# A change to a kernel

A Trainium2 kernel in raw Bass. Each change is traced through the code before it is run; then its result is given, and at the end why.

## The inputs

From the reference program:

~~~python
D_MODEL = 1024
BATCH = 1
SEQ = 2048
DEPTH = 1
CHUNK = 64
N_META = 16
D_MIX = 2 * D_MODEL
SB_WIDTH = D_MIX // 2
SB_HEAD_DIM = 64
SB_HEADS = SB_WIDTH // SB_HEAD_DIM
SB_QBLOCK = 128
SSD_WIDTH = D_MIX - SB_WIDTH
SSD_HEAD_DIM = 64
SSD_HEADS = SSD_WIDTH // SSD_HEAD_DIM
SSD_GROUPS = 2
SSD_HEADS_PER_GROUP = SSD_HEADS // SSD_GROUPS
SSD_STATE = 128
SSD_CONV = 4
SSD_XBC = SSD_WIDTH + 2 * SSD_GROUPS * SSD_STATE
IN_WIDTHS = (SB_WIDTH, SB_WIDTH, SB_WIDTH, SB_WIDTH, SSD_WIDTH, SSD_XBC, SSD_HEADS)
D_IN = sum(IN_WIDTHS)
EPS = 1e-5
DT_MIN = 1e-3
DT_MAX = 1e-1
kernel_name = "hybrid_stickbreak_ssd_block"
_drawn_inputs = setup_inputs
def setup_inputs(seed: int = 0) -> dict:
    key = jax.random.key(seed)
    ks = jax.random.split(key, 13)
    nrm = jax.random.normal
    x = nrm(ks[0], (BATCH, SEQ, D_MODEL), jnp.float32)
    meta_tokens = nrm(ks[1], (N_META, D_MODEL), jnp.float32)
    norm_w = 1.0 + 0.02 * nrm(ks[2], (DEPTH, D_MODEL), jnp.float32)
    w_in = nrm(ks[3], (DEPTH, D_MODEL, D_IN), jnp.float32) * D_MODEL ** -0.5
    conv_w = nrm(ks[4], (DEPTH, SSD_CONV, SSD_XBC), jnp.float32) * SSD_CONV ** -0.5
    conv_b = 0.02 * nrm(ks[5], (DEPTH, SSD_XBC), jnp.float32)
    dt0 = jnp.exp(jax.random.uniform(ks[6], (DEPTH, SSD_HEADS), jnp.float32,
                                     minval=math.log(DT_MIN), maxval=math.log(DT_MAX)))
    dt_bias = dt0 + jnp.log(-jnp.expm1(-dt0))
    a_log = jnp.log(jax.random.uniform(ks[7], (DEPTH, SSD_HEADS), jnp.float32, minval=1.0, maxval=16.0))
    d_skip = 1.0 + 0.1 * nrm(ks[8], (DEPTH, SSD_HEADS), jnp.float32)
    sb_norm_w = 1.0 + 0.02 * nrm(ks[9], (DEPTH, SB_WIDTH), jnp.float32)
    ssd_norm_w = 1.0 + 0.02 * nrm(ks[10], (DEPTH, SSD_WIDTH), jnp.float32)
    w_out = nrm(ks[11], (DEPTH, D_MIX, D_MODEL), jnp.float32) * D_MIX ** -0.5
    final_norm_w = 1.0 + 0.02 * nrm(ks[12], (D_MODEL,), jnp.float32)
    return {"x": x, "meta_tokens": meta_tokens, "norm_w": norm_w, "w_in": w_in,
            "conv_w": conv_w, "conv_b": conv_b, "dt_bias": dt_bias, "a_log": a_log,
            "d_skip": d_skip, "sb_norm_w": sb_norm_w, "ssd_norm_w": ssd_norm_w,
            "w_out": w_out, "final_norm_w": final_norm_w}
def setup_inputs(seed=0):
    import zlib
    import numpy as np
    out = dict(_drawn_inputs(seed))
    spreads = {}
    factors = {'meta_tokens': 2.964,
     'conv_b': 3.799,
     'sb_norm_w': 5.717,
     'ssd_norm_w': 5.745,
     'final_norm_w': 2.892}
    for name, (base, spread) in spreads.items():
        noise = np.random.default_rng([zlib.crc32(name.encode()), seed]).standard_normal(out[name].shape)
        drawn = base * np.exp(spread * noise) if base else spread * noise
        out[name] = jnp.asarray(drawn.astype(out[name].dtype))
    for name, factor in factors.items():
        out[name] = (out[name] * factor).astype(out[name].dtype)
    return out
~~~

## The kernel

This version passes the check below. Parts that the changes do not touch are left out, as marked.

~~~python
from contextlib import ExitStack
import concourse.bass as bass
from concourse import mybir
ALU = mybir.AluOpType
ACT = mybir.ActivationFunctionType
F32 = mybir.dt.float32
F32R = mybir.dt.float32r
BF16 = mybir.dt.bfloat16
P = 128
D = 1024
KB = D // P
SEQ = 2048
META = 16
T = META + SEQ
NT = SEQ // P
W = 512
NW = SEQ // W
HEAD = 64
HEADS = 16
PAIRS = HEADS // 2
STATE = 128
GROUPS = 2
HPG = HEADS // GROUPS
SPANS = 2 * HPG + 2
CONV = 4
XBC = D + 2 * GROUPS * STATE
XB = XBC // P
EPS = 1e-5
START = 4
MB = 2 * KB
Q_SCALE = HEAD ** -0.5
NEVER = -(2.0 ** 100)
class Memory:
    past = []
    def __init__(self, nc, ctx, at_once=False):
        self.nc, self.ctx, self.semaphores, self.at_once = nc, ctx, [], at_once
        ctx.callback(self.leave)
    def start(self):
        nc = self.nc
        engines = (nc.sync, nc.gpsimd, nc.scalar, nc.vector, nc.tensor)
        for n, sem in enumerate(self.semaphores):
            engines[n % len(engines)].sem_inc(sem, START)
        Memory.clear(nc)
    def leave(self):
        Memory.past.extend(self.semaphores)
        if self.at_once:
            Memory.clear(self.nc)
# ... lines 48 to 53 left out
    def sbuf(self, name, shape, dt=F32):
        return self.ctx.enter_context(self.nc.sbuf_tensor(name, shape, dt))
    def psum(self, name, shape, dt=F32):
        return self.ctx.enter_context(self.nc.psum_tensor(name, shape, dt))
    def sem(self, name):
        self.semaphores.append(self.nc.alloc_semaphore(name))
        return self.semaphores[-1]
    def sems(self, name, n):
        return [self.sem(f"{name}_{i}") for i in range(n)]
    def adopt(self, early):
        self.semaphores.extend(early.semaphores)
class Early:
    def __init__(self, nc, ctx):
        self.nc, self.ctx, self.semaphores = nc, ctx, []
    def sbuf(self, name, shape, dt=F32):
        return self.ctx.enter_context(self.nc.sbuf_tensor(name, shape, dt))
    def sem(self, name):
        self.semaphores.append(self.nc.alloc_semaphore(name))
# ... lines 72 to 77 stand in the diff
    def __init__(self, nc, ctx, norm_w, w_dt, dt_rows):
        self.norm_w, self.w_dt, self.dt_rows = norm_w, w_dt, dt_rows
        def sbuf(name, shape, dt=F32):
            return ctx.enter_context(nc.sbuf_tensor(name, shape, dt))
        self.half = sbuf("f_half", [P, 2, KB, W])
        self.meta_u = sbuf("f_meta_u", [P, KB, 2 * META])
        self.ident = sbuf("f_ident", [P, P])
        self.fold = sbuf("f_fold", [P, META])
        self.nw = sbuf("f_nw", [P, KB])
        self.power = sbuf("f_power", [P, 1])
        self.wd = sbuf("f_wd", [P, KB, 2 * META])
        self.dt_bias = sbuf("f_dt_bias", [P, HEADS])
        self.rate = sbuf("f_rate", [P, HEADS])
def front_stage(nc, x, meta, w_pairs, conv_wb, front, dt_tok, scratch):
# ... lines 92 to 100 left out
    UNITS = len(KIND)
# ... lines 102 to 105 left out
    RING, OUTS = 4, 8
    HALF = W
    TILE = META + W
    LEAD = CONV
# ... lines 110 to 142 left out
    def place(n, c):
        return ORDER[kind(n)].index(c)
# ... lines 145 to 159 left out
    def conv_steps():
        done, count = {}, 0
# ... lines 162 to 170 left out
    with ExitStack() as ctx:
        m_ = Memory(nc, ctx, at_once=True)
        half, meta_u, ident, fold, nw, power, wd = (front.half, front.meta_u, front.ident, front.fold, front.nw,
# ... lines 174 to 184 left out
        ring = m_.sbuf("f_out", [P, OUTS * TILE])
# ... lines 186 to 201 left out
        w_loaded = m_.sems("f_w_loaded", 2)
# ... lines 203 to 213 left out
        stored = m_.sems("f_stored", OUTS)
        side_first, side_kept, side_second, side_out = (m_.sem(f"f_side_{n}") for n in ("first", "kept", "second", "out"))
# ... lines 216 to 226 left out
        FIRST_TILES = NT // 2 + 1
        LAST = FIRST_TILES - 1
# ... lines 229 to 298 left out
        def values(n):
# ... lines 300 to 303 left out
        def _(sp):
# ... lines 305 to 314 left out
            def store(n, c):
# ... lines 316 to 325 left out
                first = t0 + (META - lead if name in ("k", "conv") else 0)
# ... lines 327 to 367 left out
        def _(pe):
# ... lines 369 to 378 left out
            def multiply(m):
                n, i = divmod(m, PRODUCTS)
                p, first = n // UNITS, n % UNITS == 0
# ... lines 382 to 396 left out
                hi, lo = l_hi[m % RING], l_lo[m % RING]
# ... lines 398 to 465 left out
            def turn_values(n, c):
# ... lines 467 to 476 left out
                raw = out_tile(n, c, "raw")
# ... lines 478 to 579 left out
                nc.scalar.copy(out_tile(n, 0, "raw")[:, 0:W], bank_x[:, :]).then_inc(v_raw, 1)
# ... lines 581 to 749 left out
        def _(dve):
# ... lines 751 to 757 left out
            def spare_sums(p, i, ks=range(KH)):
                for k in ks:
# ... lines 760 to 762 left out
                    if i == 1:
                        dve.wait_ge(first_weighed, START + (FIRST_TILES if k >= 2 else 8))
                        first, second = b, a
                    elif i == 2 and p:
                        await_right_sum(dve, p, 1, k)
                        dve.wait_ge(act_out, finished(LAST_CONV, CONV_ORDER[-1]))
                        first, second = d, right_source(p, 1, k)
                    elif i == 2:
                        await_right_low(dve, p, 1, k)
                        first, second = d, to
                    elif i == 4:
                        await_right_sum(dve, p, 1, k)
                        dve.wait_ge(side_first, START + 2)
                        first, second = d, b
                    else:
                        await_right_low(dve, p, 2, k)
                        first, second = c, to
# ... lines 780 to 784 left out
                    return out_tile(n, c, "raw")[:, 0:W]
# ... lines 786 to 819 left out
            def tap_step(out, shifted, blk, tap):
# ... lines 821 to 823 left out
                else:
                    dve.wait_ge(conv_step, START + conv_count[0])
                    done = nc.vector.scalar_tensor_tensor(out=out, in0=shifted, scalar=taps[:, blk, tap:tap + 1],
# ... lines 827 to 829 left out
            def convolve(n, c, part):
# ... lines 831 to 834 left out
                if part == 0:
# ... lines 836 to 845 left out
                    if meta_here(n, c % 2):
                        for tap in range(CONV):
                            first = LEAD - CONV + 1 + tap
# ... lines 849 to 866 left out
            def finish_side(n):
                dve.wait_ge(side_second, START + SIDE_AT[n] + 1)
                if SIDE[n] == "dt":
                    done = nc.vector.tensor_tensor(dt_tok[:, DT_TILE[n]:DT_TILE[n] + 4, 0, :],
                                                   side[:, 0:4 * HEADS].rearrange("p (t h) -> p t h", h=HEADS),
                                                   front.dt_bias[:, :].unsqueeze(1).to_broadcast([P, 4, HEADS]), ALU.add)
                elif SIDE[n] == "dt meta":
                    done = nc.vector.tensor_tensor(dt_tok[0:META, 0, 0, :], side[0:META, 0:HEADS],
# ... lines 875 to 1054 left out
class ScanEarly(Early):
    def __init__(self, nc, ctx, scratch, d_cols):
        super().__init__(nc, ctx)
        self.scratch, self.d_cols = scratch, d_cols
        self.upper, self.later = self.sbuf("s_upper", [P, P]), self.sbuf("s_later", [P, P])
        self.ones, self.ident = self.sbuf("s_ones", [P, P]), self.sbuf("s_ident", [P, P])
        self.d_col = self.sbuf("s_d_col", [P, KB])
        self.xc = [self.sbuf(f"s_xc{s}", [P, XB, P]) for s in range(2)]
        self.zt = [self.sbuf(f"s_zt{s}", [P, KB, P]) for s in range(2)]
        self.sums = self.sbuf("s_sums", [P, 3, NT, HEADS])
        self.lag = [self.sbuf(f"s_lag{s}", [P, GROUPS, P], F32R) for s in range(2)]
        self.rise = [self.sbuf(f"s_rise{s}", [P, GROUPS, HPG, P], F32R) for s in range(2)]
        self.rise_loaded = self.sems("s_rise_loaded", 2)
        self.d_loaded, self.filled, self.made = self.sem("d_loaded"), self.sem("s_filled"), self.sem("s_made")
        self.x_loaded, self.bc_loaded, self.zt_loaded = (self.sems(f"{n}_loaded", 2) for n in ("x", "bc", "zt"))
# ... lines 1070 to 1086 left out
    def constants(self, pool):
        nc = self.nc
        for tile in (self.upper, self.later):
            nc.gpsimd.memset(tile[:, :], 1.0).then_inc(self.filled, 1)
        nc.gpsimd.memset(self.ident[:, :], 0.0).then_inc(self.filled, 1)
        nc.gpsimd.memset(self.ones[:, :], 1.0).then_inc(self.made, 1)
        pool.wait_ge(self.filled, START + 3)
        nc.gpsimd.affine_select(out=self.upper[:, :], in_=self.upper[:, :], compare_op=ALU.is_ge, fill=0.0, base=0,
                                pattern=[[1, P]], channel_multiplier=-1).then_inc(self.made, 1)
        nc.gpsimd.affine_select(out=self.later[:, :], in_=self.later[:, :], compare_op=ALU.is_gt, fill=0.0, base=0,
                                pattern=[[-1, P]], channel_multiplier=1).then_inc(self.made, 1)
        nc.gpsimd.affine_select(out=self.ident[:, :], in_=self.ident[:, :], compare_op=ALU.not_equal, fill=1.0,
                                base=0, pattern=[[-1, P]], channel_multiplier=1).then_inc(self.made, 1)
def scan_stage(nc, scratch, dt_tok, state, scan, attention):
    with ExitStack() as ctx:
# ... lines 1102 to 1104 left out
        upper, later, ones, ident, d_col, xc, zt = (scan.upper, scan.later, scan.ones, scan.ident, scan.d_col, scan.xc,
# ... lines 1106 to 1118 left out
        pseg = m.psum("s_pseg", [P, HPG, P])
        pyo, pyd, pst = m.psum("s_pyo", [P, W]), m.psum("s_pyd", [P, W]), m.psum("s_pst", [P, W])
        def per_unit(name):
            return [m.sems(f"{name}{s}", GROUPS) for s in range(2)]
        first_xc = m.sbuf("s0_xc", [P, KB + GROUPS, META])
        first_b = m.sbuf("s0_b", [META, GROUPS, STATE])
        first_decay = m.sbuf("s0_decay", [META, HEADS])
# ... lines 1126 to 1132 stand in the diff
        first_loaded, first_turned, first_decay_ready, first_b_ready = (m.sem(f"s0_{n}") for n in (
            "loaded", "turned", "decay_ready", "b_ready"))
        first_xdt_ready, first_xde_ready, first_summed, first_state = (m.sem(f"s0_{n}") for n in (
            "xdt_ready", "xde_ready", "summed", "state"))
        d_loaded, made, x_loaded, bc_loaded, zt_loaded = scan.d_loaded, scan.made, scan.x_loaded, scan.bc_loaded, scan.zt_loaded
        bc_ready, b_ready, cbm_ready = m.sems("bc_ready", 2), m.sems("b_ready", 2), m.sems("cbm_ready", 2)
# ... lines 1139 to 1144 left out
        stored = m.sems("s_stored", GROUPS)
        m.start()
        block = ctx.enter_context(nc.Block())
        PAIRS_OF_CHUNKS = NT // 2
# ... lines 1149 to 1162 left out
        def pipeline(eng, *stages):
            EACH = 2 * GROUPS
            LAST = PAIRS_OF_CHUNKS - 1
# ... lines 1166 to 1179 left out
        def _(sp):
            def store(s, g, i):
                sp.wait_ge(gated_ready[s][g], i + 1 + START)
                sp.dma_start(scratch["mixed"][KB + g * GB:KB + (g + 1) * GB, :, bass.ds(i * (2 * P) + s * P, P)]
                             .rearrange("b p t -> p b t"), gated[g][:, :, :]).then_inc(stored[g], 16)
# ... lines 1185 to 1227 left out
        def _(pool):
# ... lines 1229 to 1243 left out
            def fade(s, g, i):
                hs = slice(g * HPG, (g + 1) * HPG)
                pool.wait_ge(off_done[s][g], i + 1 + START)
                own = state[:, g, :].rearrange("p (h c) -> p h c", h=HPG)
# ... lines 1248 to 1261 left out
        def _(pe):
# ... lines 1263 to 1286 left out
            def front(s, g, i):
# ... lines 1288 to 1297 left out
                ps, pg, count = before(s, g, i)
# ... lines 1299 to 1318 left out
            def multiply(s, g, i):
                ps, pg, count = before(s, g, i)
# ... lines 1321 to 1368 left out
        def _(dve):
# ... lines 1370 to 1373 left out
            for b, of in enumerate((pyo[:, 0:P], px[:, 0, :])):
                dve.wait_ge(cum_high, START + b + 1)
                nc.vector.tensor_tensor(by_step[1][b][:, :], of, by_step[0][b][:, :].bitcast(F32),
                                        ALU.subtract).then_inc(cum_low, 1)
# ... lines 1378 to 1391 left out
            dve.wait_ge(made, START + 4)
# ... lines 1393 to 1426 left out
def attention_units():
    units = []
    for c in range(NW):
        units += [(c, c, qi) for qi in (0, 1, 2, None, 3)]
        for k in range(c - 1, -1, -1):
# ... lines 1432 to 1444 stand in the diff
        self.ident16 = self.sbuf("a_ident16", [P, P], BF16)
        self.since = [self.sbuf(f"a_since{one}", [P, P], BF16) for one in range(2)]
        self.zeroed, self.made = self.sem("a_zeroed"), self.sem("a_made")
        self.k_loaded = [self.sems(f"k_loaded{slot}", 2) for slot in range(2)]
        self.v_loaded = self.sems("v_loaded", 2)
        self.q_loaded, self.gate_loaded = self.sems("q_loaded", 2), self.sems("gate_loaded", 2)
    def load_keys(self, sp, pair, part):
        slot = pair % 2
        t0, t1 = ((0, W + META), (W + META, T))[part]
        for tile, name in ((self.k_high, "k_hi"), (self.k_low, "k_lo")):
            sp.dma_start(tile[slot][:, t0:t1].bitcast(F32),
                         self.scratch[name][pair, :, t0:t1]).then_inc(self.k_loaded[slot][part], 16)
    def load_values(self, sp, pair):
# ... lines 1458 to 1460 left out
        sp.dma_start(self.v[slot][0:META, NT, :],
                     self.scratch["v"][SEQ:T, pair * P:(pair + 1) * P]).then_inc(self.v_loaded[slot], 16)
    def load_queries(self, sp, ch):
        pair, c, r = ch // NW, ch % NW, ch % 2
        for tile, name in ((self.q_high, "q_hi"), (self.q_low, "q_lo")):
            sp.dma_start(tile[r][:, :].bitcast(F32),
                         self.scratch[name][pair, :, c * W:(c + 1) * W]).then_inc(self.q_loaded[r], 16)
    def load_gate(self, sp, ch):
        pair, c, r = ch // NW, ch % NW, ch % 2
        sp.dma_start(self.gate[r][:, :], self.scratch["gate"][pair, :, c * W:(c + 1) * W]).then_inc(self.gate_loaded[r], 16)
    def constants(self, pool):
        nc = self.nc
        for tile in (self.ident, self.ident16, *self.since):
            nc.gpsimd.memset(tile[:, :], 0.0).then_inc(self.zeroed, 1)
        pool.wait_ge(self.zeroed, 4)
        for tile in (self.ident, self.ident16):
            nc.gpsimd.affine_select(out=tile[:, :], in_=tile[:, :], compare_op=ALU.not_equal, fill=1.0, base=0,
                                    pattern=[[-1, P]], channel_multiplier=1).then_inc(self.made, 1)
        for one in range(2):
            nc.gpsimd.affine_select(out=self.since[one][:, :], in_=self.since[one][:, :], compare_op=ALU.is_gt, fill=1.0,
                                    base=-one, pattern=[[1, P]], channel_multiplier=-1).then_inc(self.made, 1)
def attention_stage(nc, scratch, early, late):
    UNITS = attention_units()
    U = len(UNITS)
    N = PAIRS * U
    CH = PAIRS * NW
    QB = W // P
    KEEPS, RS, AS, ATS = 3, 6, 10, 3
# ... lines 1489 to 1513 left out
    BY_REAL = [n for n in range(N) if not is_tail(n)]
    def side(n):
        return REAL[n]
    def group(n):
        c, k, _ = unit(n)
        first = next(x for x in range(n, -2, -1) if x < 0 or (chunk_of(x), unit(x)[1]) != (chunk_of(n), k)) + 1
        return first, QB + 1 if c == k else QB
    GROUP = [group(n) for n in range(N)]
    def member(n, qi):
        first, count = GROUP[n]
# ... lines 1524 to 1535 left out
    EVACS = {engine: [sum((on_act(x // 2, x % 2)) == (engine == "act") for x in range(y)) for y in range(2 * N + 1)]
             for engine in ("act", "dve")}
    def last_of_chunk(ch):
        return max(n for n in range(ch // NW * U, (ch // NW + 1) * U) if chunk_of(n) == ch)
    LAST = [last_of_chunk(ch) for ch in range(CH)]
    with ExitStack() as ctx:
        m_ = Memory(nc, ctx)
        def ring(name, n, shape, dt=F32):
            return [m_.sbuf(f"a_{name}{r}", list(shape), dt) for r in range(n)]
        m_.adopt(early)
        k_high, k_low, q_high, q_low, v, gate = early.k_high, early.k_low, early.q_high, early.q_low, early.v, early.gate
# ... lines 1547 to 1553 stand in the diff
        turn = [m_.psum(f"a_turn{h}", [P, W]) for h in range(2)]
        o = m_.psum("a_o", [P, W])
        floor_words = m_.psum("a_floor", [P, W])
        floor = floor_words[:, :].bitcast(BF16)
# ... lines 1558 to 1564 stand in the diff
        turned = m_.sems("a_turned", 2)
        wt_act, wt_dve = m_.sem("wt_act"), m_.sem("wt_dve")
        applied, out_ready = m_.sem("applied"), m_.sem("out_ready")
        m_.start()
        block = ctx.enter_context(nc.Block())
# ... lines 1570 to 1575 left out
        def _(sp):
# ... lines 1577 to 1582 left out
            for ch in range(CH):
                pair, c = ch // NW, ch % NW
                if ch + 2 < CH:
                    sp.wait_ge(z_ready, START + LAST[ch] + 1)
                    early.load_queries(sp, ch + 2)
                if c == NW - 1 and pair + 2 < PAIRS:
                    sp.wait_ge(z_ready, START + LAST[ch] + 1)
                    for part in range(2):
                        early.load_keys(sp, pair + 2, part)
                sp.wait_ge(out_ready, START + ch + 1)
                sp.dma_start(scratch["mixed"][pair, :, c * W:(c + 1) * W], out[ch % 2][:, :]).then_inc(stored[ch % 2], 16)
                if ch + 2 < CH:
                    early.load_gate(sp, ch + 2)
# ... lines 1596 to 1612 stand in the diff
                c, k, qi = unit(n)
                pair, ch = n // U, chunk_of(n)
                slot, qb = pair % 2, QB - 1 if qi is None else qi
                if n == 0 or chunk_of(n - 1) != ch:
                    pe.wait_ge(q_loaded[ch % 2], START + 32 * (ch // 2 + 1))
# ... lines 1618 to 1630 left out
                mm.then_inc(z_ready, 1)
            def turn_block(m):
                first, count = GROUP[m]
# ... lines 1634 to 1646 left out
            def apply(m):
                b, j, first_q, rows = block_of(m)
                pair, ch = m // U, chunk_of(m)
                first = m == 0 or chunk_of(m - 1) != ch
                if first:
                    if ch % NW == 0:
                        pe.wait_ge(v_loaded[pair % 2], START + 32 * (pair // 2 + 1))
                    if ch >= 1:
                        pe.wait_ge(out_ready, START + ch)
# ... lines 1656 to 1661 left out
                mm.then_inc(applied, 1)
            pe.wait_ge(made, START + 4)
# ... lines 1664 to 1680 left out
        def _(act):
            nc.scalar.preload_act_table_set("sigmoid_and_others")
            def sigmoids(n):
                tn = width(n)
                lo = W + 1 if is_tail(n) else 0
                act.wait_ge(z_ready, START + n + 1)
# ... lines 1687 to 1712 left out
        def _(dve):
# ... lines 1714 to 1737 left out
                        mm.then_inc(scanned, 1)
            def gated(ch):
# ... lines 1740 to 1746 stand in the diff
                    scan(n, 0)
                if 0 <= n - LAG < N:
# ... lines 1749 to 1753 left out
                if n - LAG - 1 in LAST:
                    gated(LAST.index(n - LAG - 1))
# ... lines 1756 to 1762 left out
        def _(pool):
# ... lines 1764 to 1768 left out
            def weigh(n):
                r = REAL[n]
                tn = mult_width(n)
                if r >= AS:
                    first, count = GROUP[BY_REAL[r - AS]]
                    for h in range(2):
                        pool.wait_ge(turned[h], START + first + count)
# ... lines 1776 to 1780 left out
                done = nc.gpsimd.tensor_tensor(tile[:, :, 0:tn], beta[r % KEEPS][:, :, 0:tn], rest[r % RS][:, :, 1:tn + 1],
# ... lines 1782 to 1791 left out
            def older(part, first):
                return nc.gpsimd.affine_select(out=part, in_=part, compare_op=ALU.is_gt, fill=0.0, base=-first,
                                               pattern=[[0, 2], [-1, part.shape[2]]], channel_multiplier=1)
            for n in range(N):
                if not is_tail(n):
                    weigh(n)
            late.weigh(pool, 1)
# ... lines 1799 to 1804 stand in the diff
        self.scratch, self.w_out, self.group_w = scratch, w_out, group_w
        self.h = [self.sbuf(f"o_h{s}", [P, D]) for s in range(2)]
        self.y = [self.sbuf(f"o_y{s}", [P, D]) for s in range(2)]
        self.g = [self.sbuf("o_g0", [P, MB, P])]
        self.g_hi, self.g_lo = [self.sbuf("o_g_hi0", [P, MB, P], F32R)], [self.sbuf("o_g_lo0", [P, MB, P], F32R)]
        self.first_hi, self.first_lo = self.sbuf("o_first_hi", [P, D], F32R), self.sbuf("o_first_lo", [P, D], F32R)
        self.sq_sum = [self.sbuf("o_sq_sum0", [P, 2, P])]
# ... lines 1812 to 1831 stand in the diff
                         self.scratch["mixed"][q * KB:(q + 1) * KB, :, bass.ds(i * (2 * P) + s * P, P)]
                         .rearrange("b p t -> p b t")).then_inc(self.g_loaded[s][q], 16)
    def load_first(self, sp):
        self.load_g(sp, 0, 0)
# ... lines 1836 to 1842 left out
    def weight_high(self, act):
        act.wait_ge(self.w_loaded[0], 16)
        self.nc.scalar.activation(self.first_hi[:, :], self.staging[0][:, :], ACT.Copy).then_inc(self.w_high, 1)
    def weight_low(self, dve):
        dve.wait_ge(self.w_high, 1)
        self.nc.vector.tensor_tensor(self.first_lo[:, :], self.staging[0][:, :], self.first_hi[:, :].bitcast(F32),
                                     ALU.subtract).then_inc(self.w_low, 1)
# ... lines 1850 to 1860 left out
    def high(self, act, q):
        act.wait_ge(self.ssd_weighed if q else self.weighed[0], 1)
        self.nc.scalar.activation(self.half_of(self.g_hi[0], q), self.half_of(self.g[0], q),
                                  ACT.Copy).then_inc(self.ssd_high if q else self.g_high[0], 1)
    def low(self, pool, q):
        pool.wait_ge(self.ssd_weighed if q else self.weighed[0], 1)
        pool.wait_ge(self.ssd_high if q else self.g_high[0], 1)
        self.nc.gpsimd.tensor_tensor(self.half_of(self.g_lo[0], q), self.half_of(self.g[0], q),
                                     self.half_of(self.g_hi[0], q).bitcast(F32), ALU.subtract).then_inc(self.ssd_low if q else self.g_low[0], 1)
def output_stage(nc, scratch, x, final_w, out, early):
# ... lines 1871 to 1878 stand in the diff
        early.g_hi.append(m.sbuf("o_g_hi1", [P, MB, P], F32R))
        early.g_lo.append(m.sbuf("o_g_lo1", [P, MB, P], F32R))
# ... lines 1881 to 1888 stand in the diff
        f_var = [m.sbuf(f"o_f_var{s}", [P, 1]) for s in range(2)]
        f_rstd = [m.sbuf(f"o_f_rstd{s}", [P, 1]) for s in range(2)]
        pss = m.psum("o_pss", [P, 2])
# ... lines 1892 to 1901 stand in the diff
            own.append(m.sem(name))
        g_loaded = early.g_loaded
        h_loaded = m.sems("h_loaded", 2)
        squared, reduced = early.squared, early.reduced
        weighed, g_high, g_low = early.weighed, early.g_high, early.g_low
        ssq_ready, var_ready, rstd_ready = m.sems("o_ssq_ready", 2), m.sems("o_var_ready", 2), m.sems("o_rstd_ready", 2)
        acc_ready = [[m.sems(f"o_acc_ready{s}{n}", 2) for n in range(NH)] for s in range(2)]
        half_added = [m.sems(f"half_added{s}", NH) for s in range(2)]
        added = [m.sems(f"added{s}", NH) for s in range(2)]
        f_ssq_ready, f_var_ready, f_rstd_ready = (m.sems(n, 2) for n in ("f_ssq_ready", "f_var_ready", "f_rstd_ready"))
        y_ready, stored = m.sems("y_ready", 2), m.sems("o_stored", 2)
        m.start()
        block = ctx.enter_context(nc.Block())
# ... lines 1915 to 1922 stand in the diff
                if not (isinstance(i, int) and i == 0):
                    front(1, i)
# ... lines 1925 to 1931 left out
            body(LOOPS - 1, False)
        @block.sync
# ... lines 1934 to 1948 stand in the diff
                sp.wait_ge(g_low[s], i + 1 + START)
                early.load_g(sp, s, i + 1)
            def step(i, more):
# ... lines 1952 to 1954 left out
                for s in range(2):
                    sp.wait_ge(y_ready[s], i + 1 + START)
                    sp.dma_start(out[0, bass.ds(i * (2 * P) + s * P, P), :], y[s][:, :]).then_inc(stored[s], 16)
                    if more:
                        load_h(s, i + 1)
            with sp.Fori(0, LOOPS - 1) as i:
                step(i, True)
            step(LOOPS - 1, False)
            for s in range(2):
# ... lines 1964 to 1971 stand in the diff
                nc.gpsimd.tensor_tensor(rstd[s][:, :], var[s][:, :], power[:, :], ALU.pow).then_inc(rstd_ready[s], 1)
                pool.wait_ge(f_var_ready[s], i + 1 + START)
                nc.gpsimd.tensor_tensor(f_rstd[s][:, :], f_var[s][:, :], power[:, 0:1], ALU.pow).then_inc(f_rstd_ready[s], 1)
            pipeline(pool, lambda s, i: None, back, lambda: back(0, 0))
        @block.tensor
        def _(pe):
            pe.wait_ge(made, START + 2)
            def sums_of_squares(s, i):
                pe.wait_ge(var_ready[1 - s], i + s + START)
                for q in range(2):
                    pe.wait_ge(reduced[s][q], i + 1 + START)
                    last = nc.tensor.matmul(pss[:, q:q + 1], sq_sum[s][:, q, :], ones[:, :], start=True, stop=True)
# ... lines 1984 to 1990 stand in the diff
                                          stop=(k == (q + 1) * KB - 1 and lhs is g_lo))
                if k == (q + 1) * KB - 1:
                    mm.then_inc(acc_ready[s][n][q], 1)
            def opening():
# ... lines 1995 to 2007 stand in the diff
                for n in range(NH):
# ... lines 2009 to 2015 left out
                    if n == 0:
                        sums_of_squares(s, i)
            pipeline(pe, lambda s, i: None, back, opening)
# ... lines 2019 to 2026 stand in the diff
                    act.wait_ge(reduced[1 - s][q], i + s + START)
                    nc.scalar.activation(squares[q][:, :], g[s][:, q * KB:(q + 1) * KB, :].rearrange("p b t -> p (b t)"),
                                         ACT.Square).then_inc(squared[s][q], 1)
            def high(s, i):
                act.wait_ge(weighed[s], i + 1 + START)
                act.wait_ge(acc_ready[s][NH - 1][1], i + START)
                nc.scalar.activation(g_hi[s][:, :, :], g[s][:, :, :], ACT.Copy).then_inc(g_high[s], 1)
            def front(s, i):
                square(s, i)
                high(s, i)
# ... lines 2037 to 2045 stand in the diff
                act.wait_ge(added[s][NH - 1], i + 1 + START)
                nc.scalar.activation(h[s][:, :], y[s][:, :], ACT.Square,
                                     accum_out=f_ssq[s][:, :]).then_inc(f_ssq_ready[s], 1)
            pipeline(act, front, back, opening)
        @block.vector
# ... lines 2051 to 2058 stand in the diff
                    if q == 0:
                        dve.wait_ge(ssq_ready[s], i + START)
# ... lines 2061 to 2066 left out
            def low(s, i):
                dve.wait_ge(g_high[s], i + 1 + START)
                nc.vector.tensor_tensor(g_lo[s][:, :, :], g[s][:, :, :], g_hi[s][:, :, :].bitcast(F32),
                                        ALU.subtract).then_inc(g_low[s], 1)
            def front(s, i):
                reduce(s, i)
                weigh(s, i)
                low(s, i)
# ... lines 2075 to 2081 stand in the diff
                reduce(1, 0)
            def back(s, i):
                dve.wait_ge(ssq_ready[s], i + 1 + START)
                nc.vector.tensor_scalar(var[s][:, :], pss[:, :], 1.0 / D, EPS, ALU.mult, ALU.add).then_inc(var_ready[s], 1)
                dve.wait_ge(rstd_ready[s], i + 1 + START)
                dve.wait_ge(h_loaded[s], i * 16 + 16 + START)
                dve.wait_ge(stored[s], i * 16 + START)
# ... lines 2089 to 2101 left out
                if isinstance(i, int) and i == 0 and s == 0:
                    dve.wait_ge(fw_loaded, START + 16)
# ... lines 2104 to 2106 left out
def hybrid_block(nc, x, meta, norm_w, w_pairs, w_dt, conv_wb, dt_rows, d_cols, group_w, w_out, final_w, out):
    shapes = {"k_hi": [PAIRS, P, T], "k_lo": [PAIRS, P, T], "q_hi": [PAIRS, P, SEQ], "q_lo": [PAIRS, P, SEQ],
              "cum": [NT, GROUPS, 2, HPG, P], "xbc": [XB, P, T], "gate": [MB, P, SEQ], "v": [T, D], "mixed": [MB, P, SEQ]}
    scratch = {name: nc.dram_tensor(f"scratch_{name}", shape, F32, kind="Internal").ap() for name, shape in shapes.items()}
    with ExitStack() as ctx:
        dt_tok = ctx.enter_context(nc.sbuf_tensor("dt_tok", [P, NT + 1, 2, HEADS], F32))
        with ExitStack() as of_front:
            front = Front(nc, of_front, norm_w, w_dt, dt_rows)
# ... lines 2115 to 2121 stand in the diff
                scan_stage(nc, scratch, dt_tok, state, scan, attention)
            attention_stage(nc, scratch, attention, output)
        output_stage(nc, scratch, x, final_w, out, output)
        Memory.clear(nc)
        nc.all_engine_barrier()
def kernel(x, meta_tokens, norm_w, w_in, conv_w, conv_b, dt_bias, a_log, d_skip, sb_norm_w, ssd_norm_w, w_out,
# ... lines 2128 to 2161 left out
~~~

## The check

Each version is built for the chip and then run in the instruction-level simulator with its race detector on. The run must end, and the outputs must be finite and agree with the reference within bounds. A version can fail by a data race, a semaphore race, a deadlock, NaN or inf, wrong values, a read of memory that it has not written, or a refusal by the build. The simulator fills memory that was never written with NaN and refuses most reads of bytes that still belong to an earlier tile.

## Change 1, to the kernel above

~~~diff
--- before.py
+++ after.py
@@ -72,6 +72,10 @@
         return self.semaphores[-1]
     def sems(self, name, n):
         return [self.sem(f"{name}_{i}") for i in range(n)]
+def over_raw(nc, ctx, name, shape):
+    with nc.sbuf_tensor(f"{name}_raw", shape, F32) as raw:
+        pass
+    return ctx.enter_context(nc.sbuf_tensor(name, shape, F32R)), raw
 def spread(column_block, n):
     return column_block.unsqueeze(2).to_broadcast([column_block.shape[0], column_block.shape[1], n])
 class Front:
@@ -1126,7 +1130,7 @@
         first_xdt, first_xde = m.sbuf("s0_xdt", [META, D]), m.sbuf("s0_xde", [META, D])
         steps = m.sbuf("s0_steps", [P, NT, HEADS])
         by_step = [[m.sbuf(f"s0_by_step{q}{b}", [P, P], F32R) for b in range(2)] for q in range(2)]
-        own = m.sbuf("s0_own", [2 * HPG, HPG, P])
+        own = attention.late.fw[0:2 * HPG, :].rearrange("p (h c) -> p h c", h=HPG)
         steps_ready, cum_done, sums_done, sums_ready, cum_high, cum_low, cum_stored = (m.sem(f"s0_{n}") for n in (
             "steps_ready", "cum_done", "sums_done", "sums_ready", "cum_high", "cum_low", "cum_stored"))
         lag_ones, rise_zero, own_step, own_kept = (m.sem(f"s0_{n}") for n in ("lag_ones", "rise_zero", "own_step", "own_kept"))
@@ -1432,13 +1436,14 @@
             units += [(c, k, qi) for qi in range(W // P)]
     return units
 class AttentionEarly(Early):
-    def __init__(self, nc, ctx, scratch):
+    def __init__(self, nc, ctx, scratch, late):
         super().__init__(nc, ctx)
-        self.scratch = scratch
+        self.scratch, self.late = scratch, late
         def ring(name, n, shape, dt=F32):
             return [self.sbuf(f"a_{name}{r}", list(shape), dt) for r in range(n)]
-        self.k_high, self.k_low = ring("k_high", 2, (P, T), F32R), ring("k_low", 2, (P, T), F32R)
-        self.v = ring("v", 2, (P, NT + 1, P))
+        self.k_high = [late.keys[:, 0, :], self.sbuf("a_k_high1", [P, T], F32R)]
+        self.k_low = [late.keys[:, 1, :], self.sbuf("a_k_low1", [P, T], F32R)]
+        self.v = [late.values, self.sbuf("a_v1", [P, NT + 1, P])]
         self.q_high, self.q_low = ring("q_high", 2, (P, W), F32R), ring("q_low", 2, (P, W), F32R)
         self.gate = ring("gate", 2, (P, W))
         self.ident = self.sbuf("a_ident", [P, P])
@@ -1547,7 +1552,7 @@
         ident, ident16, since = early.ident, early.ident16, early.since
         keep, beta = ring("keep", KEEPS, (P, 2, SIDE)), ring("beta", KEEPS, (P, 2, SIDE))
         rest = ring("rest", RS, (P, 2, SIDE + 1))
-        out = ring("out", 2, (P, W))
+        out = [late.fw[:, r * W:(r + 1) * W] for r in range(2)]
         w = ring("w", AS, (P, 2, SIDE))
         wt = ring("wt", ATS, (P, 2, W))
         z = [m_.psum(f"a_z{r}", [P, 2, W]) for r in range(2)]
@@ -1558,7 +1563,7 @@
         filled, made, floor_ready = m_.sem("a_filled"), early.made, m_.sem("floor_ready")
         FILLED = 2 * RS + 2 * KEEPS
         k_loaded, v_loaded, q_loaded, gate_loaded = early.k_loaded, early.v_loaded, early.q_loaded, early.gate_loaded
-        stored = m_.sems("a_stored", 2)
+        stored = late.mixed
         z_ready, keep_ready, beta_ready = m_.sem("z_ready"), m_.sem("keep_ready"), m_.sem("beta_ready")
         scanned, w_ready, padded = m_.sem("scanned"), m_.sem("w_ready"), m_.sem("padded")
         weighed = m_.sem("a_weighed")
@@ -1596,17 +1601,22 @@
                 if c == NW - 1 and pair + 2 < PAIRS:
                     sp.wait_ge(applied, START + LAST[ch] + 1)
                     early.load_values(sp, pair + 2)
+                if ch == CH - NW:
+                    sp.wait_ge(z_ready, START + LAST[ch - 1] + 1)
+                    for j in range(4, 8):
+                        late.load_weight(sp, j)
+                    sp.wait_ge(applied, START + LAST[ch - 1] + 1)
+                    for j in range(8, 10):
+                        late.load_weight(sp, j)
                 if ch == CH - 2:
                     late.load_weights(sp)
-                    sp.wait_ge(stored[0], START + 16 * (CH - NW) // 2 + 16)
+                    sp.wait_ge(stored[0], 16 * (CH - NW) // 2 + 16)
                     late.load_first(sp)
             sp.wait_ge(late.reduced[0][0], 1)
-            late.load_weight(sp, len(late.staging) - 1)
+            late.load_weight(sp, 3)
             sp.wait_ge(late.w_high, 1)
             sp.wait_ge(late.w_low, 1)
-            late.load_weight(sp, len(late.staging))
-            for r in range(2):
-                sp.wait_ge(stored[r], START + 16 * CH // 2)
+            late.load_weight(sp, 10)
         @block.tensor
         def _(pe):
             def scores(n):
@@ -1740,7 +1750,7 @@
                 dve.wait_ge(applied, START + LAST[ch] + 1)
                 dve.wait_ge(gate_loaded[ch % 2], START + 16 * (ch // 2 + 1))
                 if ch >= 2:
-                    dve.wait_ge(stored[ch % 2], START + 16 * (ch // 2))
+                    dve.wait_ge(stored[ch % 2], 16 * (ch // 2))
                 nc.vector.tensor_tensor(out[ch % 2][:, :], gate[ch % 2][:, :], o[:, :], ALU.mult).then_inc(out_ready, 1)
             for n in range(N + LAG + 2):
                 if n < N and not is_tail(n):
@@ -1799,6 +1809,7 @@
             late.weigh(pool, 0)
             late.low(pool, 1)
             late.low(pool, 0)
+            late.constants(pool)
 class OutputEarly(Early):
     def __init__(self, nc, ctx, scratch, w_out, group_w):
         super().__init__(nc, ctx)
@@ -1812,20 +1823,41 @@
         self.gw = self.sbuf("o_gw", [P, MB])
         self.staging = self.h + self.y
         self.squares = self.staging[-1]
-        self.w_loaded = self.sems("o_w_loaded", len(self.staging))
+        self.keys, self.keys_raw = over_raw(nc, ctx, "o_keys", [P, 2, T])
+        self.values = self.sbuf("o_values", [P, NT + 1, P])
+        self.fw = self.sbuf("o_fw", [P, D])
+        self.ones, self.power = self.sbuf("o_ones", [P, 1]), self.sbuf("o_power", [P, 2])
+        self.made = self.sem("o_made")
+        self.mixed = self.sems("o_mixed", 2)
+        self.w_loaded = self.sems("o_w_loaded", 4)
         self.g_loaded = [self.sems("g_loaded0", 2)]
         self.gw_loaded = self.sem("gw_loaded")
         self.w_high, self.w_low = self.sem("o_w_high"), self.sem("o_w_low")
         self.squared, self.reduced = [self.sems("squared0", 2)], [self.sems("reduced0", 2)]
         self.weighed, self.g_high, self.g_low = self.sems("weighed", 1), self.sems("g_high", 1), self.sems("g_low", 1)
         self.ssd_weighed, self.ssd_high, self.ssd_low = (self.sem(f"ssd_{n}") for n in ("weighed", "high", "low"))
+    def key_block(self, tile, b):
+        return tile[:, b // 2, b % 2 * D:(b % 2 + 1) * D]
+    def raw(self, j):
+        if j < 4:
+            return self.staging[j][:, :]
+        if j < 8:
+            return self.key_block(self.keys_raw, j - 4)
+        if j < 10:
+            return self.values[:, (j - 8) * KB:(j - 7) * KB, :].rearrange("p b c -> p (b c)")
+        return self.staging[0][:, :]
     def load_weight(self, sp, j):
-        r = j % len(self.staging)
-        sp.dma_start(self.staging[r][:, :], self.w_out[:, (j + KB) % MB, :]).then_inc(self.w_loaded[r], 16)
+        sp.dma_start(self.raw(j), self.w_out[:, (j + KB) % MB, :]).then_inc(self.landed(j)[0], 16)
+    def landed(self, j):
+        which, loads = {0: (0, 1), 1: (1, 2), 2: (1, 2), 3: (2, 1), 10: (0, 2)}.get(j, (3, 6))
+        return self.w_loaded[which], 16 * loads
     def load_weights(self, sp):
         sp.dma_start(self.gw[:, :], self.group_w).then_inc(self.gw_loaded, 16)
-        for j in range(len(self.staging) - 1):
+        for j in range(3):
             self.load_weight(sp, j)
+    def constants(self, pool):
+        self.nc.gpsimd.memset(self.ones[:, :], 1.0).then_inc(self.made, 1)
+        self.nc.gpsimd.memset(self.power[:, :], -0.5).then_inc(self.made, 1)
     def load_g(self, sp, s, i):
         for q in (1, 0):
             sp.dma_start(self.g[s][:, q * KB:(q + 1) * KB, :],
@@ -1871,8 +1903,10 @@
     with ExitStack() as ctx:
         m = Memory(nc, ctx)
         NH = D // W
+        IN_PLACE = 11
         later_hi = m.sbuf("o_w_hi", [P, MB - 1, D], F32R)
-        later_lo = m.sbuf("o_w_lo", [P, MB - 1, D], F32R)
+        low_early, low_middle = (m.sbuf(f"o_w_lo_{n}", [P, 3, D], F32R) for n in ("early", "middle"))
+        low_last, raw_last = over_raw(nc, ctx, "o_w_lo_last", [P, MB - IN_PLACE, D])
         m.adopt(early)
         early.g.append(m.sbuf("o_g1", [P, MB, P]))
         g, h, y = early.g, early.h, early.y
@@ -1881,8 +1915,7 @@
         early.sq_sum.append(m.sbuf("o_sq_sum1", [P, 2, P]))
         g_hi, g_lo, sq_sum, gw = early.g_hi, early.g_lo, early.sq_sum, early.gw
         squares = [m.sbuf(f"o_squares{q}", [P, D]) for q in range(2)]
-        fw = m.sbuf("o_fw", [P, D])
-        ones, power = m.sbuf("o_ones", [P, 1]), m.sbuf("o_power", [P, 2])
+        fw, ones, power = early.fw, early.ones, early.power
         var = [m.sbuf(f"o_var{s}", [P, 2]) for s in range(2)]
         rstd = [m.sbuf(f"o_rstd{s}", [P, 2]) for s in range(2)]
         f_ssq = [m.sbuf(f"o_f_ssq{s}", [P, 1]) for s in range(2)]
@@ -1892,10 +1925,8 @@
         left = [[m.psum(f"o_acc{s}0{q}", [P, W]) for q in range(2)] for s in range(2)]
         right = [m.psum(f"o_acc1{q}", [P, W]) for q in range(2)]
         acc = [[left[s], right] for s in range(2)]
-        made, fw_loaded = m.sem("o_made"), m.sem("fw_loaded")
-        staging = early.staging
-        STAGES = len(staging)
-        w_loaded, w_high, w_low = early.w_loaded, early.w_high, early.w_low
+        made, fw_loaded = early.made, m.sem("fw_loaded")
+        w_loaded, w_high, w_low = m.sems("o_w_last", MB - IN_PLACE), early.w_high, early.w_low
         for own, name in ((early.g_loaded, "g_loaded1"), (early.squared, "squared1"), (early.reduced, "reduced1")):
             own.append(m.sems(name, 2))
         for own, name in ((early.weighed, "weighed1"), (early.g_high, "g_high1"), (early.g_low, "g_low1")):
@@ -1915,8 +1946,18 @@
         LOOPS = NT // 2
         def place(k):
             return (k - KB) % MB
-        def weight(first, later, k):
-            return later[:, place(k) - 1, :] if place(k) else first[:, :]
+        def weight_hi(j):
+            return later_hi[:, j - 1, :] if j else early.first_hi[:, :]
+        def weight_lo(j):
+            if j == 0:
+                return early.first_lo[:, :]
+            if j < 4:
+                return low_early[:, j - 1, :]
+            if j < 8:
+                return early.key_block(early.keys, j - 4)
+            return low_middle[:, j - 8, :] if j < IN_PLACE else low_last[:, j - IN_PLACE, :]
+        def raw(j):
+            return early.raw(j) if j < IN_PLACE else raw_last[:, j - IN_PLACE, :]
         def pipeline(eng, front, back, opening):
             opening()
             def body(i, more):
@@ -1934,15 +1975,15 @@
         def _(sp):
             def load_h(s, i):
                 sp.dma_start(h[s][:, :], x[0, bass.ds(i * (2 * P) + s * P, P), :]).then_inc(h_loaded[s], 16)
-            for j in range(STAGES + 1, MB + 2):
-                if j == MB - 6:
-                    early.load_g(sp, 1, 0)
-                sp.wait_ge(w_high, j - STAGES + 1 + START)
-                sp.wait_ge(w_low, j - STAGES + 1 + START)
-                if j < MB:
-                    early.load_weight(sp, j)
-                else:
-                    load_h(j - MB, 0)
+            for r in range(2):
+                sp.wait_ge(early.mixed[r], START + 16 * PAIRS * NW // 2)
+            early.load_g(sp, 1, 0)
+            for j in range(IN_PLACE, MB):
+                sp.dma_start(raw(j), early.w_out[:, (j + KB) % MB, :]).then_inc(w_loaded[j - IN_PLACE], 16)
+            for s, j in ((1, 1), (0, IN_PLACE - 1)):
+                sp.wait_ge(w_high, j + 1 + START)
+                sp.wait_ge(w_low, j + 1 + START)
+                load_h(s, 0)
             sp.dma_start(fw[:, :], final_w.to_broadcast([P, D])).then_inc(fw_loaded, 16)
             def reload_g(s, i):
                 sp.wait_ge(g_high[s], i + 1 + START)
@@ -1964,8 +2005,6 @@
                 sp.wait_ge(stored[s], 16 * LOOPS + START)
         @block.gpsimd
         def _(pool):
-            nc.gpsimd.memset(ones[:, :], 1.0).then_inc(made, 1)
-            nc.gpsimd.memset(power[:, :], -0.5).then_inc(made, 1)
             pool.wait_ge(made, START + 2)
             def back(s, i):
                 pool.wait_ge(var_ready[s], i + 1 + START)
@@ -1984,7 +2023,7 @@
                 last.then_inc(ssq_ready[s], 1)
             def product(s, n, q, k):
                 cols = slice(n * W, (n + 1) * W)
-                hi, lo = weight(early.first_hi, later_hi, k), weight(early.first_lo, later_lo, k)
+                hi, lo = weight_hi(place(k)), weight_lo(place(k))
                 for lhs, rhs in ((g_hi, hi), (g_hi, lo), (g_lo, hi)):
                     mm = nc.tensor.matmul(acc[s][n][q][:, :], lhs[s][:, k, :], rhs[:, cols],
                                           start=(k == q * KB and lhs is g_hi and rhs is hi),
@@ -1995,13 +2034,14 @@
                 pe.wait_ge(g_high[0], START + 1)
                 pe.wait_ge(early.ssd_low, START + 1)
                 pe.wait_ge(g_low[0], START + 1)
-                sums_of_squares(0, 0)
                 for q in (1, 0):
                     for k in range(q * KB, (q + 1) * KB):
                         pe.wait_ge(w_high, place(k) + 1 + START)
                         pe.wait_ge(w_low, place(k) + 1 + START)
                         for n in range(NH):
                             product(0, n, q, k)
+                    if q == 1:
+                        sums_of_squares(0, 0)
             def back(s, i):
                 pe.wait_ge(g_high[s], i + 1 + START)
                 pe.wait_ge(g_low[s], i + 1 + START)
@@ -2019,8 +2059,12 @@
         @block.scalar
         def _(act):
             def weight_high(j):
-                act.wait_ge(w_loaded[j % STAGES], 16 * (j // STAGES + 1) + START)
-                nc.scalar.activation(later_hi[:, j - 1, :], staging[j % STAGES][:, :], ACT.Copy).then_inc(w_high, 1)
+                if j < IN_PLACE:
+                    landed, count = early.landed(j)
+                    act.wait_ge(landed, count + START)
+                else:
+                    act.wait_ge(w_loaded[j - IN_PLACE], 16 + START)
+                nc.scalar.activation(weight_hi(j), raw(j), ACT.Copy).then_inc(w_high, 1)
             def square(s, i):
                 for q in range(2):
                     act.wait_ge(g_loaded[s][q], i * 16 + 16 + START)
@@ -2037,9 +2081,9 @@
             def opening():
                 for j in range(1, MB):
                     weight_high(j)
-                    if j == MB - 5:
+                    if j == MB - 7:
                         square(1, 0)
-                    if j == MB - 3:
+                    if j == MB - 4:
                         high(1, 0)
                 back(0, 0)
             def back(s, i):
@@ -2051,8 +2095,7 @@
         def _(dve):
             def weight_low(j):
                 dve.wait_ge(w_high, j + 1 + START)
-                nc.vector.tensor_tensor(later_lo[:, j - 1, :], staging[j % STAGES][:, :], later_hi[:, j - 1, :].bitcast(F32),
-                                        ALU.subtract).then_inc(w_low, 1)
+                nc.vector.tensor_tensor(weight_lo(j), raw(j), weight_hi(j).bitcast(F32), ALU.subtract).then_inc(w_low, 1)
             def reduce(s, i):
                 for q in range(2):
                     dve.wait_ge(squared[s][q], i + 1 + START)
@@ -2075,7 +2118,7 @@
             def opening():
                 for j in range(1, MB):
                     weight_low(j)
-                    if j == MB - 4:
+                    if j == MB - 6:
                         weigh(1, 0)
                 low(1, 0)
                 back(0, 0)
@@ -2115,7 +2158,7 @@
             front_stage(nc, x, meta, w_pairs, conv_wb, front, dt_tok, scratch)
         output = OutputEarly(nc, ctx, scratch, w_out, group_w)
         with ExitStack() as of_attention:
-            attention = AttentionEarly(nc, of_attention, scratch)
+            attention = AttentionEarly(nc, of_attention, scratch, output)
             with ExitStack() as of_scan:
                 scan = ScanEarly(nc, of_scan, scratch, d_cols)
                 state = of_scan.enter_context(nc.sbuf_tensor("state", [P, GROUPS, W], F32))
~~~

### Trace

1. Hunks in order.
- `over_raw` is added: it allocates and frees an F32 tensor, then allocates an F32R one of the same shape.
- Scan: `own` becomes a [16, 8, 128] view of `late.fw`.
- `AttentionEarly`: slot 0 of keys and values comes from `late.keys` and `late.values`.
- Attention: `out` is the two halves of `late.fw`; `stored` is `late.mixed`, with START dropped from its waits.
- SP: weights 4..9 load at ch 28, then 0..2, 3 and 10; the final stored waits go.
- Pool: `late.constants`.
- `OutputEarly`: new tiles, semaphores, `raw` and `landed`.
- Output: the low weights are split in four places, with new loads, a new place for `sums_of_squares`, and side steps two or one blocks earlier.

2. `own`: D = 1024 = 8*128, so the view has the old shape. Do `own` and `out` overlap in time? `own` belongs to the scan and `out` to the attention stage, whose `m_.start()` and `Block` follow the scan's block. In attention, DVE alone writes `out` and SP's DMA reads it. The halves are [P, 512] F32, a legal output for the multiply that reads `o` in PSUM.

3. `mixed` counts. CH = 32, so each parity gets 16 stores, 256 in all. The semaphore belongs to `OutputEarly`, which is adopted only in the output stage, so START is absent during attention. DVE at ch 2 waits for 16 and at ch 30 for 240. `load_first` waits 16*28//2+16 = 240, the stores of ch 0..28. Could store 30 fill that count early? Store 30 needs `out_ready` 31, which DVE gives only after seeing 240. The partial-count hazard that the Trainium skill's DMA page describes for two DMAs on one semaphore is shut out.

4. The removed final waits. Stores may still read `fw` and write `scratch["mixed"]` as attention ends. `fw` stays allocated. Output SP waits `START + 16*8*4//2` = 4+256 on both parities before `early.load_g(sp, 1, 0)` and before the `final_w` DMA into `fw`. START plus every store is needed, so the START increment may land in any order. `mixed` is not in attention's list, so leaving attention does not put it in `past`.

5. Loads at ch 28. Slot 0 last serves pair 6, since pair 7 uses slot 1. `z_ready >= START + LAST[27] + 1` covers all pair 6 scores; LAST[27] = 7U-1. `applied` at the same index covers the reads of `v`. PE waited for the key and value loads itself, so the older DMAs have landed. Blocks 4..7 take columns 0..1023 and 1024..2047 of each row, within T = 2064. Blocks 8 and 9 take value blocks 0..7 and 8..15 of 17.

6. Can `landed` be met by a wrong load? j=0 takes 16 on `w_loaded[0]`, and load 10 is issued only after `w_high` and `w_low` reach 1, so 32 means both. j=1,2 wait for 32, all of semaphore 1. j=3 waits for 16 on semaphore 2. j=4..9 wait for 96, all six loads. The output stage adds START to each. Index 3 exists in the list of four.

7. Are the aliased bytes read under the name that wrote them? The DMA writes `keys_raw`; ACT and DVE read `keys_raw`; DVE writes `keys`; PE reads `keys`. `raw_last` and `low_last` follow the same chain. The in-place subtract reads and writes equal addresses element by element in fp32, where the skill's Vector page allows `tensor_tensor` no two-port mode, so no half runs ahead. ACT has read raw before, since `weight_low` waits `w_high >= j+1+START`; PE waits `w_low`. The address match rests on freeing and then at once allocating an equal size. Whether the allocator or simulator objects to using the freed handle is not printed.

8. Indices: low j=1..3 go to early 0..2, j=4..7 to the key blocks, j=8..10 to middle 0..2, j=11..15 to last 0..4. j=0 is `first_lo`. `product` holds `hi` in a variable, so `lhs is g_hi and rhs is hi` still holds once.

9. Staging reuse. h[1] holds j=1 and reloads after both counts reach 2+START; h[0] holds j=10 and reloads after 11+START. y[0] and y[1] hold j=2 and 3. DVE `back(0,0)` waits `ssq_ready[0]`, which PE now gives after the q=1 products that required `w_low` 8, so those reads are over before y is written.

10. Deadlock question. ACT: weight 9, square(1,0), weight 10, 11, 12, high(1,0). DVE: low 10, weigh(1,0), low 11. DVE's low 10 needs ACT's high 10, issued after square, the same relation as 11 to 12 before. high(1,0) needs `weighed[1]`, behind only low 10. square needs `g_loaded[1]`, whose SP waits depend only on old stores. PE's moved `sums_of_squares(0, 0)` waits `var_ready[1] >= START` and values reduced in attention. No cycle.

11. Constants. Pool adds 2 to `made` at the end of attention; output Pool and PE wait START+2. `ones` and `power` are written there before any read.

12. Space in bytes. Output early: staging 16384, g 8192, g_hi and g_lo 16384, first 8192, sq_sum 1024, gw 64, keys 16512, values 8704, fw 4096, constants 12, giving 79564. Output adds 61440+45056+8192+16384+1024+8192 and dt_tok 2176, giving 222028 plus small columns. The passing output formed 213196 the same way, above 208 KiB (212992), so that reserve is not the limit here; 224 KiB is 229376. Attention grows by 12 bytes: 25216 moves to the early object, `out` becomes `fw`, and the constants are new. The scan trades `own` for `fw` likewise.

13. The raw loads into `low_last` write bytes of freed attention tiles. The only attention DMAs left unawaited there read `fw`, are not in that region, and the new block starts after attention's.

14. Nothing traced fails. The riskiest access is the in-place low weight through `keys_raw` and `keys`; it closes on `dve.wait_ge(w_high, j + 1 + START)` and PE's `w_low` wait. The forecast is a pass, with remaining doubt over the freed handle.

Verdict before the run: it passes the check (chance of passing: 80 in 100).

### Result

The version failed with a semaphore race.

~~~text
SemaphoreRace: Activation (I-30947) increments semaphore 110:o_w_high from 8 to 9 and is not ordered after PE (I-30270)'s wait for it >= 5, which can be met by SP (I-30076) (incremented it to 5) and also by this update: on hardware the wait may pass after either.
~~~

## Trying a fix

PE's `pe.wait_ge(w_high, place(k) + 1 + START)` asks for 5 at place 0: one increment from attention plus SP's START of 4. ACT's increments for blocks 1 to 4 also make 5 without START; the fourth is the reported 8 to 9. Nothing orders it after PE's wait or SP's addition. `start` picks the adder by `n % len(engines)`. `o_w_high` was number 7, given to ACT, and `o_w_low` 8, given to DVE: their own producers. The new `o_made` and `o_mixed` ahead of them make these 10 and 11, so SP and Pool add START. The same slip therefore sits in `o_w_low`. Every START must precede the output block. A barrier after `m.start()` gives that for all its semaphores; reordering the list would only restore a chance assignment.

~~~diff
--- before.py
+++ after.py
@@ -1943,4 +1943,5 @@
         y_ready, stored = m.sems("y_ready", 2), m.sems("o_stored", 2)
         m.start()
+        nc.all_engine_barrier()
         block = ctx.enter_context(nc.Block())
         LOOPS = NT // 2
~~~

After the barrier, ACT's later increments follow both increments that PE's wait for 5 counts, and DVE's follow those on `o_w_low`. No count or tile changes. Each engine reaches the barrier after its attention work, and outstanding DMAs need no engine, so no deadlock is expected. The remaining doubt is a second fault later in the output stage, chiefly the reads and writes through the freed `raw_last` handle. Chance of passing: 80 in 100.

The patched version passed the check.

The run confirms that the barrier clears the reported race and that nothing else in the check fails; the patched version was not run on a chip. `o_w_low` drew no message of its own. The barrier adds more order than needed: "Every START must precede the output block" is too strong, since the message shows the need for the addition to `o_w_high`, and the printed code for the one to `o_w_low`; neither shows it for the rest. Any overlap of engines across that point is given up.

## Why change 1 failed

An increment that a wait did not count is safe when ordered after the wait, or after the increments that the wait counted. Before the change, program order on ACT and DVE gave the second.

By the code's arithmetic only the checker objects to this pair. A late START leaves the count 4 too low, so PE passes later, with more weights ready. The repair removes an ambiguity but no wrong data.

The trace in hindsight. No step asked which engine the unchanged line `engines[n % len(engines)].sem_inc(sem, START)` picks for the counters that are still incremented in the output stage. Step 4 used START on `mixed`, where every store must be counted, and its remark that START may land in any order holds there. Steps 7 and 9 then relied on `w_high` and `w_low` waits without asking who adds START to them, and step 14's "Nothing traced fails" rests on that gap.

In the passing kernel ACT could likewise reach its fourth copy without a wait on PE; only the old indices protected it. Step 13's "only" is false: no printed attention line waits for weight load 10 either. That load writes `h[0]`, and the other weight loads left unawaited there write other `OutputEarly` tiles, all outside the freed region, so the step's conclusion stands. The byte sums of step 12 recount correctly. The aliasing doubt of steps 7 and 14 is no fault under this check: the patched version keeps those lines and passes.

To carry over. When a change adds, removes or reorders semaphores in a list whose index picks the engine of a base increment, recompute that engine for each counter still incremented in the new stage. Then check whether a later increment that could meet a wait in place of the base increment is ordered after neither that wait nor the increments that it counts.
